# A change to a kernel

A Trainium2 kernel in raw Bass. Each change is traced through the code before it is run; then its result is given, and at the end why.

## The inputs

From the reference program:

~~~python
D_MODEL = 1024
BATCH = 1
SEQ = 2048
DEPTH = 1
HEAD_DIM = 64
N_HEADS = D_MODEL // HEAD_DIM
N_HEADS_A = N_HEADS // 2
N_KV_A = N_HEADS_A // 4
N_HEADS_B = N_HEADS - N_HEADS_A
N_KV_B = N_HEADS_B // 4
D_FF = 4 * D_MODEL
GRID_W = 64
BLOCK = 128
WINDOW = 128
N_BUCKETS = 32
MAX_DISTANCE = 128
ROPE_THETA = 10000.0
EPS = 1e-6
NEG_INF = -1e30
IN_WIDTHS = (N_HEADS_A * HEAD_DIM, N_KV_A * HEAD_DIM, N_KV_A * HEAD_DIM,
             N_HEADS_B * HEAD_DIM, N_KV_B * HEAD_DIM, N_KV_B * HEAD_DIM)
IN_TOTAL = sum(IN_WIDTHS)
kernel_name = "hybrid_axial_global_window_sink_encoder"
_drawn_inputs = setup_inputs
def setup_inputs(seed: int = 0) -> dict:
    key = jax.random.key(seed)
    ks = jax.random.split(key, 16)
    f32 = jnp.float32
    def gain(k, shape):
        return 1.0 + 0.02 * jax.random.normal(k, shape, f32)
    return {
        "x": jax.random.normal(ks[0], (BATCH, SEQ, D_MODEL), f32),
        "w_in": jax.random.normal(ks[1], (DEPTH, D_MODEL, IN_TOTAL), f32) * D_MODEL ** -0.5,
        "w_o": jax.random.normal(ks[2], (DEPTH, D_MODEL, D_MODEL), f32) * D_MODEL ** -0.5,
        "g_pre_mix": gain(ks[3], (DEPTH, D_MODEL)),
        "g_post_mix": gain(ks[4], (DEPTH, D_MODEL)),
        "q_norm_a": gain(ks[5], (DEPTH, HEAD_DIM)),
        "k_norm_a": gain(ks[6], (DEPTH, HEAD_DIM)),
        "sink_b": 0.5 * jax.random.normal(ks[7], (DEPTH, N_HEADS_B), f32),
        "rel_bias": 0.5 * jax.random.normal(ks[8], (N_BUCKETS, N_HEADS_B), f32),
        "g_pre_ffn": gain(ks[9], (DEPTH, D_MODEL)),
        "w_ffn_up": jax.random.normal(ks[10], (DEPTH, D_MODEL, D_FF), f32) * D_MODEL ** -0.5,
        "w_ffn_down": jax.random.normal(ks[11], (DEPTH, D_FF, D_MODEL), f32) * D_FF ** -0.5,
        "g_post_ffn": gain(ks[12], (DEPTH, D_MODEL)),
    }
def setup_inputs(seed=0):
    import zlib
    import numpy as np
    out = dict(_drawn_inputs(seed))
    spreads = {}
    factors = {'g_post_mix': 10.369,
     'q_norm_a': 8.0,
     'k_norm_a': 8.0,
     'sink_b': 64.0,
     'g_pre_ffn': 37.899,
     'g_post_ffn': 59.894}
    for name, (base, spread) in spreads.items():
        noise = np.random.default_rng([zlib.crc32(name.encode()), seed]).standard_normal(out[name].shape)
        drawn = base * np.exp(spread * noise) if base else spread * noise
        out[name] = __import__('jax').numpy.asarray(drawn.astype(out[name].dtype))
    for name, factor in factors.items():
        out[name] = (out[name] * factor).astype(out[name].dtype)
    return out
~~~

## The kernel

This version passes the check below. Parts that the changes do not touch are left out, as marked.

~~~python
from contextlib import ExitStack
import numpy as np
import concourse.bass as bass
from concourse import mybir
F32 = mybir.dt.float32
F32R = mybir.dt.float32r
ACT = mybir.ActivationFunctionType
ALU = mybir.AluOpType
AX = mybir.AxisListType.X
P = 128
D = 1024
SEQ = 2048
FF = 4 * D
HD = 64
HEADS = D // HD
NG = 2
GRP = 4
KT = D // P
NT = SEQ // P
IN_TOTAL = 1536
WINDOW = 128
SPAN = 3 * P
# ... lines 23 to 29 left out
QB = 512
NB = 512
FC = FF // P
CH = 512
NC = SEQ // CH
# ... lines 35 to 48 left out
def make_alloc(nc, ctx):
    def sb(name, shape, dt=F32):
        return ctx.enter_context(nc.sbuf_tensor(name, shape, dt))
    def ps(name, shape):
        return ctx.enter_context(nc.psum_tensor(name, shape, F32))
    def sem(name):
        return ctx.enter_context(nc.semaphore(name))
    return sb, ps, sem
# ... lines 57 to 60 left out
def project(nc, a, scratch):
    TURNED = 768 + P
    BLOCKS = 5
    with ExitStack() as ctx:
        sb, ps, sem = make_alloc(nc, ctx)
# ... lines 66 to 83 left out
        zero = rot[:, 0:NG]
# ... lines 85 to 97 left out
        v_out = flat[:, 20 * P:24 * P].rearrange("p (s g c) -> p s g c", s=2, g=NG)
# ... lines 99 to 101 left out
        def sem(name):
            scratch["early_sems"].append(ctx.enter_context(nc.semaphore(name)))
            return scratch["early_sems"][-1]
# ... lines 105 to 120 left out
        stored = [sem(f"stored{s}") for s in range(2)]
# ... lines 122 to 128 left out
        for g in range(NT // GRP):
            rows = [(4 * g + i, c) for i in range(GRP) for c in range(2)]
            blocks = [("block", BLOCKS * g + j) for j in range(BLOCKS)]
            uses += rows[0:6] + blocks + rows[6:] if g < NT // GRP - 1 else rows + blocks
        for i, use in enumerate(uses):
            bank_of[use] = i % 3
        def width(c):
            return slice(0, NB) if c == 0 else slice(NB, TURNED)
        def block_heads(j):
            return (scratch["q_t"], 8 + 2 * j, slice(HD, 2 * HD), slice(0, HD)) if j < 4 else (scratch["k_t"], NG, slice(0, HD), slice(HD, 2 * HD))
        block = ctx.enter_context(nc.Block())
        @block.sync
        def _(sp):
# ... lines 142 to 144 left out
            def load_w(k):
                if k >= 6:
                    sp.wait_ge(w_lo_made, k - 5)
                for to, of in ((slice(0, 768), slice(0, 768)), (slice(TURNED, IN_TOTAL), slice(768, 1408)), (slice(768, TURNED), slice(1408, IN_TOTAL))):
# ... lines 149 to 166 left out
            def store_turned(t):
# ... lines 168 to 170 left out
                sp.dma_start(k_cols[t][:, 0:NG], qk_t[:, s, 8:10]).then_inc(qk_stored[s], 16)
            def store_block(g, j):
                n = BLOCKS * g + j
                home, first, hi_rows, lo_rows = block_heads(j)
                cols = slice(g * NB, (g + 1) * NB)
                sp.wait_ge(local_lo_made, n + 1)
                for i in range(2):
                    half_rows = slice(i * HD, (i + 1) * HD)
# ... lines 179 to 194 left out
            for s in range(2):
                sp.wait_ge(qk_stored[s], 32 * (NT // 2))
                sp.wait_ge(stored[s], 16 * (NT // 2))
# ... lines 198 to 201 left out
        def _(act):
# ... lines 203 to 213 left out
            def evacuate(t, c):
                s = t % 2
                act.wait_ge(rows_done, 2 * t + c + 1)
                rows = pj[:, bank_of[t, c]]
                if c == 0:
                    at_least(act, head_var_made, t)
                    nc.scalar.activation(squares[:, 0:NB], rows, ACT.Square)
                    at_least(act, post_done, t - 1)
                    at_least(act, v_stored[s], 16 * (t // 2))
                else:
                    nc.scalar.activation(squares[:, NB:], rows[:, 0:P], ACT.Square)
                    at_least(act, stored[s], 16 * (t // 2))
                    nc.scalar.activation(v_out[:, s, :, 0:HD].bitcast(F32R), heads_view(rows[:, P:2 * P], NG), ACT.Copy)
                nc.scalar.activation(proj[:, s, width(c)], pj[:, bank_of[t, c], 0:width(c).stop - width(c).start], ACT.Copy).then_inc(evacuated, 1)
            def store_v(t):
                s = t % 2
                act.wait_ge(evacuated, 2 * t + 2)
                act.dma_start(scratch["v_win"][t + 1], heads_view(proj[:, s, 768:TURNED], NG)).then_inc(v_stored[s], 16)
            def store_global_v(t):
                s = t % 2
                act.wait_ge(v_made, t + 1)
                act.dma_start(scratch["v_glob"][t], v_out[:, s]).then_inc(stored[s], 16)
# ... lines 236 to 278 left out
        def _(pool):
# ... lines 280 to 296 left out
        def _(dve):
# ... lines 298 to 308 left out
            def xt_low(t):
                dve.wait_ge(xt_hi_made, t + 1)
                cols = slice(t % GRP * P, (t % GRP + 1) * P)
# ... lines 312 to 321 left out
            def head_roots(t):
# ... lines 323 to 328 left out
                nc.vector.tensor_tensor(v_out[:, s, :, HD:], heads_view(proj[:, s, 640:768], NG), v_out[:, s, :, 0:HD], ALU.subtract).then_inc(v_made, 1)
            def heads(t):
# ... lines 331 to 376 left out
            for t in range(NT):
# ... lines 378 to 381 left out
                heads(t)
# ... lines 383 to 391 left out
        def _(pe):
# ... lines 393 to 406 left out
            def step(t, c, k):
                cols = slice(t % GRP * P, (t % GRP + 1) * P)
# ... lines 409 to 417 left out
            def local_block(g, j):
# ... lines 419 to 421 left out
                cols = slice(TURNED + j * P, TURNED + (j + 1) * P)
# ... lines 423 to 467 left out
def local_queries(eng, scratch, tile, rows, n, landed):
    b, g = n // NG, n % NG
    heads = slice(8 + GRP * g, 8 + GRP * (g + 1))
    slot = tile[0:rows.stop - rows.start, n % 4]
    eng.dma_start(slot.bitcast(F32).rearrange("p (h c) -> p h c", h=GRP),
                  scratch["q_t"].rearrange("h p (t c) -> t p h c", c=P)[b][rows, heads]).then_inc(landed, 16)
def attend_global(nc, a, scratch):
    ITER = GRP * (SEQ // QB)
    TOTAL = NG * ITER
    UNITS = NT // 2
    HC = SEQ // QB
    QT = QB // P
    PAIRS = QT * SEQ // (2 * NB)
    LAG = 2
    SLOTS = 4
    QS = 4
    EARLY = 3
    BY_ADDS = UNITS - 1
    ADDS = BY_ADDS
    ONE_LOW, ONE_HIGH = HD, HD + 32
    with ExitStack() as ctx:
        sb, ps, _ = make_alloc(nc, ctx)
        def sem(name):
            scratch["early_sems"].append(ctx.enter_context(nc.semaphore(name)))
            return scratch["early_sems"][-1]
        kt = sb("kt", [P, NG, 2, SEQ], F32R)
        v = sb("v", [P, NT, NG, 2 * HD], F32R)
        v_one = sb("v_one", [P, NT, NG, 2 * HD], F32R)
        q_all = sb("q_all", [P, QS, QB], F32R)
        q_max = sb("q_max", [P, QS, QB], F32R)
        p_hi = sb("p_hi", [P, SLOTS, 2 * QB], F32R)
        p_lo = sb("p_lo", [P, SLOTS, 2 * QB], F32R)
        p_sum = sb("p_sum", [P, 2, 2 * QB])
        part_max = sb("part_max", [P, 2, QT, PAIRS // QT])
        row_max = sb("row_max", [P, 2, QT], F32R)
        o_a = sb("o_a", [P, 2, QB])
        o_b = sb("o_b", [P, 2, QB])
        o_down = sb("o_down", [P, 2, QB])
        o_half = sb("o_half", [P, QB])
        o_sum = sb("o_sum", [P, 2, QB])
        ones_high = sb("g_ones_high", [P, 2 * HD])
        ones_low = sb("g_ones_low", [P, 2 * HD], F32R)
        table = sb("table", [N_BUCKETS + 1, 8])
        onehot = sb("onehot", [N_BUCKETS + 1, 512])
        bias_row = sb("bias_row_sb", [8, 512])
        wkt, wq_all, wq_one = scratch["wkt"], scratch["wq_all"], scratch["wq_one"]
        s_ps = ps("s_ps", [P, 4, NB])
        m_ps = ps("m_ps", [P, 2, NB])
        oa_ps = ps("oa_ps", [P, NB])
# ... lines 517 to 520 left out
        row_stored, row_spread = sem("g_row_stored"), sem("g_row_spread")
        local_filled, local_loaded = sem("g_local_filled"), sem("g_local_loaded")
        k_loaded = [[sem(f"g_k_loaded{g}{c}") for c in range(2)] for g in range(NG)]
        k_low_loaded = [sem(f"g_k_low_loaded{g}") for g in range(NG)]
        v_loaded = [sem(f"g_v_loaded{g}") for g in range(NG)]
        v_copied = sem("g_v_copied")
        q_loaded = [sem(f"g_q_loaded{s}") for s in range(QS)]
        max_product, max_reduced = sem("g_max_product"), sem("g_max_reduced")
        max_ready = sem("g_max_ready")
        max_placed = [sem(f"g_max_placed{s}") for s in range(2)]
        scores_ready, p_hi_ready, probs_ready = sem("g_scores_ready"), sem("g_p_hi_ready"), sem("g_probs_ready")
        p_lo_ready, added = sem("g_p_lo_ready"), sem("g_added")
        high_used, low_used, sum_used = sem("g_high_used"), sem("g_low_used"), sem("g_sum_used")
        oa_kept, ob_kept = sem("g_oa_kept"), sem("g_ob_kept")
        shifted = [sem(f"g_shifted{s}") for s in range(2)]
        summed = sem("g_summed")
        den_stored = [sem(f"g_den_stored{s}") for s in range(2)]
        o_stored = [sem(f"g_o_stored{s}") for s in range(2)]
        def pair_of(n, u):
# ... lines 540 to 545 stand in the diff
            eng.dma_start(kt[0:HD, g, 1].bitcast(F32), scratch["k_t"][g, HD:2 * HD]).then_inc(k_low_loaded[g], 16)
        def load_v(eng, g):
            eng.dma_start(v[:, :, g].bitcast(F32), scratch["v_glob"][:, :, g].rearrange("t p c -> p t c")).then_inc(v_loaded[g], 16)
        block = ctx.enter_context(nc.Block())
        @block.sync
        def _(sp):
            def load_q(n):
                at_least(sp, scores_ready, UNITS * (n - QS + 1))
                sp.dma_start(q_all[:, n % QS].bitcast(F32), q_chunks[n // HC, n % HC]).then_inc(q_loaded[n % QS], 16)
                sp.dma_start(q_max[0:HD, n % QS].bitcast(F32), q_chunks[n // HC, n % HC, HD:2 * HD]).then_inc(q_loaded[n % QS], 16)
            def load_k(g):
                for c in range(2):
                    cols = slice(c * 2 * NB, (c + 1) * 2 * NB)
                    for half in (slice(0, HD), slice(HD, 2 * HD)):
                        sp.dma_start(kt[half, g, 0, cols].bitcast(F32), scratch["k_t"][g, 0:HD, cols]).then_inc(k_loaded[g][c], 16)
            def place_max(n):
                sp.wait_ge(max_ready, n + 1)
                for t in range(QT):
                    row = q_max[HD:HD + 1, n % QS, t * P:(t + 1) * P].bitcast(F32)
# ... lines 565 to 578 left out
            def load_local_keys(c):
                cols = slice(P + c * SEQ // 4, P + (c + 1) * SEQ // 4)
                from_cols = slice(c * SEQ // 4, (c + 1) * SEQ // 4)
                keys = scratch["k_t"].rearrange("g p n -> p g n")[:, NG:, from_cols]
                for half in (slice(0, HD), slice(HD, 2 * HD)):
                    sp.dma_start(wkt[half, :, 0, cols].bitcast(F32), keys[0:HD]).then_inc(local_loaded, 16)
                sp.dma_start(wkt[0:HD, :, 1, cols].bitcast(F32), keys[HD:]).then_inc(local_loaded, 16)
            load_q(0)
            load_k(0)
            load_q(1)
            load_q(2)
            place_max(0)
            for n in range(TOTAL):
                if n % ITER == 1 and n // ITER + 1 < NG:
                    load_k(n // ITER + 1)
                if n % ITER == 2 and n // ITER + 1 < NG:
                    load_k_low(sp, n // ITER + 1)
                    load_v(sp, n // ITER + 1)
                if TOTAL - 16 <= n < TOTAL - 12:
                    load_local_keys(n - TOTAL + 16)
# ... lines 599 to 604 stand in the diff
                    load_q(n + 3)
                if n > 0:
                    shift(n - 1)
                if n + 1 < TOTAL:
                    place_max(n + 1)
                if n == 1:
                    sp.wait_ge(row_ready, 1)
                    sp.dma_start(scratch["bias_row"], bias_row[:]).then_inc(row_stored, 16)
                if 4 <= n < 12:
                    sp.wait_ge(row_stored, 16)
                    sp.dma_start(scratch["bias"][n - 4], scratch["bias_row"][n - 4:n - 3].to_broadcast([P, 512])).then_inc(row_spread, 16)
                if n > 0:
                    store(n - 1)
            shift(TOTAL - 1)
# ... lines 619 to 626 stand in the diff
                sp.wait_ge(den_stored[s], 32 * (TOTAL // 2))
        @block.gpsimd
        def _(pool):
            nc.gpsimd.memset(table[N_BUCKETS:N_BUCKETS + 1], 1.0).then_inc(filled, 1)
            nc.gpsimd.memset(kt[HD:HD + 1, :, 1, :].bitcast(F32), -1.0).then_inc(filled, 1)
            pool.drain()
            nc.gpsimd.memset(v_one[:, :, :, HD:ONE_HIGH].bitcast(F32), 1.0)
            pool.drain()
            nc.gpsimd.memset(v_one[:, :, :, ONE_HIGH:].bitcast(F32), 0.0).then_inc(filled, 1)
            pool.drain()
            nc.gpsimd.memset(ones_high[:, 0:ONE_HIGH], 0.0)
            pool.drain()
            nc.gpsimd.memset(ones_high[:, ONE_HIGH:], 1.0)
            nc.gpsimd.memset(ones_low[:].bitcast(F32), 0.0)
            pool.drain()
            nc.gpsimd.memset(ones_low[:, ONE_LOW:ONE_HIGH].bitcast(F32), 1.0).then_inc(filled, 1)
            pool.drain()
            nc.gpsimd.memset(wkt[HD:HD + 1, :, 1].bitcast(F32), 0.0)
            nc.gpsimd.memset(wq_one[HD:HD + 1].bitcast(F32), 1.0)
            pool.drain()
            for end in (0, SEQ + P):
# ... lines 648 to 660 left out
            for n in range(TOTAL):
                s = n % 2
                for u in range(1, BY_ADDS):
# ... lines 664 to 666 left out
                    pool.wait_ge(p_hi_ready, UNITS * n + u + 1)
                    first = p_hi[:, (UNITS * n) % SLOTS].bitcast(F32) if u == 1 else p_sum[:, s]
                    nc.gpsimd.tensor_tensor(p_sum[:, s], first, p_hi[:, (UNITS * n + u) % SLOTS].bitcast(F32), ALU.add).then_inc(added, 1)
# ... lines 670 to 675 left out
        def _(act):
            def keep_a(n):
                s = n % 2
                act.wait_ge(high_used, UNITS * (n + 1))
# ... lines 680 to 682 left out
            def keep_b(n):
                s = n % 2
                act.wait_ge(low_used, UNITS * (n + 1))
# ... lines 686 to 688 left out
            def exponentials(n, u):
                at = UNITS * n + u
                slot = at % SLOTS
                scored = s_ps[:, 2 * (u % 2):2 * (u % 2) + 2].rearrange("p b c -> p (b c)")
                act.wait_ge(scores_ready, at + 1)
                at_least(act, high_used, at - SLOTS + 1)
                before = at - SLOTS
                if at >= SLOTS and before % UNITS < BY_ADDS:
                    act.wait_ge(added, ADDS * (before // UNITS) + max(before % UNITS, 1))
                nc.scalar.activation(p_hi[:, slot], scored, ACT.Exp).then_inc(p_hi_ready, 1)
                nc.scalar.activation(scored, scored, ACT.Exp).then_inc(probs_ready, 1)
            def copy_v(g):
                act.wait_ge(v_loaded[g], 16)
                nc.scalar.activation(v_one[:, :, g, 0:HD], v[:, :, g, 0:HD].bitcast(F32), ACT.Copy).then_inc(v_copied, 1)
# ... lines 703 to 708 left out
            for n in range(TOTAL):
                for u in range(UNITS):
                    if u == 4 and n % ITER == ITER - 2 and n // ITER + 1 < NG:
                        copy_v(n // ITER + 1)
# ... lines 713 to 723 left out
        def _(dve):
# ... lines 725 to 733 left out
            def low(n, u):
                at = UNITS * n + u
# ... lines 736 to 747 left out
            for n in range(TOTAL):
                for u in range(UNITS):
                    if n > 0 or u > 0:
                        low(n if u else n - 1, (u - 1) % UNITS)
# ... lines 752 to 754 left out
            low(TOTAL - 1, UNITS - 1)
        @block.tensor
        def _(pe):
            def max_products(n, m):
# ... lines 759 to 761 left out
                pe.wait_ge(k_loaded[n // ITER][m % (PAIRS // QT)], 32)
# ... lines 763 to 768 left out
                for e in range(2):
                    last = nc.tensor.matmul(bank[:, e], q_all[:, n % QS, t * P:(t + 1) * P],
                                            kt[:, n // ITER, 0, (c + e) * NB:(c + e + 1) * NB], start=True, stop=True)
                last.then_inc(max_product, 1)
            def scores(n, u):
                at = UNITS * n + u
                g = n // ITER
# ... lines 776 to 782 left out
                for e in range(2):
                    keys = slice((2 * u + e) * P, (2 * u + e + 1) * P)
                    bank = s_ps[:, 2 * (u % 2) + e]
                    nc.tensor.matmul(bank, kt[:, g, 0, keys], q_all[:, n % QS], start=True, stop=False)
                    last = nc.tensor.matmul(bank, kt[0:HD + 1, g, 1, keys], q_max[0:HD + 1, n % QS], start=False, stop=True)
                last.then_inc(scores_ready, 1)
            def weigh(n, u):
                at = UNITS * n + u
                g = n // ITER
                slot = at % SLOTS
                pe.wait_ge(p_hi_ready, at + 1)
                if u == 0 and n % ITER == 0:
# ... lines 795 to 798 left out
                for e in range(2):
                    last = nc.tensor.matmul(oa_ps[:], v[:, 2 * u + e, g], p_hi[:, slot, e * QB:(e + 1) * QB],
                                            start=(u == 0 and e == 0), stop=(u == UNITS - 1 and e == 1))
# ... lines 802 to 807 left out
                for e in range(2):
                    last = nc.tensor.matmul(ob_ps[:], v_one[:, 2 * u + e, g], p_lo[:, slot, e * QB:(e + 1) * QB],
                                            start=(u == 0 and e == 0), stop=(u == UNITS - 1 and e == 1))
# ... lines 811 to 823 left out
            for n in range(TOTAL):
                for u in range(UNITS):
                    at = UNITS * n + u
# ... lines 827 to 830 left out
                    if at >= LAG:
                        weigh((at - LAG) // UNITS, (at - LAG) % UNITS)
                    if u == 4 and n > 0:
                        total(n - 1, False)
            for u in range(UNITS - LAG, UNITS):
                weigh(TOTAL - 1, u)
            pe.wait_ge(ob_kept, TOTAL)
            total(TOTAL - 1, True)
def sum_and_scale_loads(eng, scratch, t, s, landed):
    sums = scratch["o_t"].rearrange("(j e) p (t c) -> t e p j c", e=2, c=P)
    for e in range(2):
        eng.dma_start(scratch["sums"][e * HD:(e + 1) * HD, s], sums[t, e]).then_inc(landed, 16)
    for part in range(2):
        rows = scratch["rden"][part].rearrange("(j e) (t c) -> t e j c", e=2, c=P)
        eng.dma_start(scratch["rd"][part * HD:(part + 1) * HD:32, s].bitcast(F32), rows[t]).then_inc(landed, 16)
def attend_window(nc, a, scratch):
    TOTAL = NT * NG
    QS = 4
    SB = 3
    with ExitStack() as ctx:
        sb, ps, sem = make_alloc(nc, ctx)
# ... lines 852 to 858 stand in the diff
        minus_one = sb("w_minus_one", [P, GRP])
        row_max = sb("w_row_max", [P, 2, GRP])
        neg_max = sb("w_neg_max", [P, 2, GRP])
        sums = sb("w_sums", [P, 2, GRP])
        sink_gap = sb("w_sink_gap", [P, 2, GRP])
        sink_exp = sb("w_sink_exp", [P, 2, GRP])
        den = sb("w_g_den", [P, 2, P])
        den_sum = sb("w_g_den_sum", [P, P])
        rden_all = sb("w_g_rden", [P, P])
        rden_hi = sb("w_g_rden_hi", [P, P], F32R)
# ... lines 869 to 875 stand in the diff
        o = room[:, 2 * GRP * P:2 * GRP * (P + HD)].rearrange("p (s h c) -> p s h c", s=2, h=GRP)
        ta_ps = ps("w_ta", [P, GRP, P])
# ... lines 878 to 884 stand in the diff
        fold_made = sem("w_fold_made")
        den_loaded, den_inverted, rden_stored = sem("w_den_loaded"), sem("w_den_inverted"), sem("w_rden_stored")
        scores_done, biased, max_ready = sem("w_scores_done"), sem("w_biased"), sem("w_max_ready")
# ... lines 888 to 896 stand in the diff
        v_spans = [bass.AP(tensor=v_rows.tensor, offset=v_rows.offset + g * HD,
                           ap=[[P * NG * HD, NT], [NG * HD, P], [P * NG * HD, 3], [1, HD]]) for g in range(NG)]
        block = ctx.enter_context(nc.Block())
        @block.sync
        def _(sp):
            def load_q(n):
                at_least(sp, scores_done, GRP * (n - QS + 1))
                for tile, part in ((q_all, slice(0, 2 * HD)), (q_one, slice(HD, 2 * HD))):
                    local_queries(sp, scratch, tile, part, n, q_loaded[n % QS])
# ... lines 906 to 914 stand in the diff
                sp.dma_start(den[:, j], scratch["den"][j].rearrange("n (t q) -> (n t) q", q=P)).then_inc(den_loaded, 16)
            def store(n, b, g):
                sp.wait_ge(o_ready, n + 1)
                cols = slice(GRP * HD * g, GRP * HD * (g + 1))
                sp.dma_start(scratch["mix"][b][:, cols], o[:, g].rearrange("p h c -> p (h c)")).then_inc(stored[g], 16)
            def step(n, g, b):
                if n > 0 and n + 3 < TOTAL:
                    load_q(n + 3)
                if 0 < n < TOTAL - 1:
                    load_v(n + 1)
                if n == 6:
                    sp.wait_ge(den_inverted, 1)
                    for part, tile in enumerate((rden_hi, rden_lo)):
                        sp.dma_start(scratch["rden"][part].rearrange("h (t q) -> (h t) q", q=P), tile[:].bitcast(F32)).then_inc(rden_stored, 16)
                if 8 <= n < 8 + KT:
                    sp.dma_start(scratch["w_o_raw"][:, n - 8], w_o_tiles[n - 8]).then_inc(ahead_loaded, 16)
                if n == 18:
                    sp.wait_ge(rd_filled, 1)
                    sp.wait_ge(rden_stored, 32)
                    for t in range(2):
                        sum_and_scale_loads(sp, scratch, t, t, ahead_loaded)
                if not (isinstance(n, int) and n < 4):
                    store(n - 4, b - 2, g)
            every(sp, NT, step)
            for n in range(TOTAL - 4, TOTAL):
                store(n, n // NG, n % NG)
                if n == TOTAL - 3:
                    for g in range(NG):
# ... lines 943 to 950 stand in the diff
            nc.gpsimd.memset(one[:], 1.0)
            nc.gpsimd.memset(minus_one[:], -1.0)
            pool.drain()
            def gap(n, s):
                pool.wait_ge(max_ready, n + 1)
                at_least(pool, sink_ready, n - 1)
                nc.gpsimd.tensor_tensor(sink_gap[:, s], sink[:, GRP * s:GRP * (s + 1)], neg_max[:, s], ALU.add).then_inc(gap_ready, 1)
            def denominator(n, s):
                at_least(pool, rden_ready, n)
                pool.wait_ge(sink_ready, n + 1)
                nc.gpsimd.tensor_tensor(total[:], sums[:, s], sink_exp[:, s], ALU.add)
                pool.drain()
                at_least(pool, o_ready, n - 1)
                nc.gpsimd.tensor_tensor(rden[:, s], total[:], minus_one[:], ALU.pow).then_inc(rden_ready, 1)
            def split_v(n, s, b):
                pool.wait_ge(v_loaded[s], 16 * (b + 1))
                at_least(pool, weighed, n - 1)
                nc.gpsimd.tensor_tensor(v[:, s, :, 0:HD], v_in[:, s], spread(one[:].unsqueeze(2), [P, SPAN // P, HD]), ALU.mult)
                pool.drain()
# ... lines 970 to 990 left out
        def _(act):
            def exponentials(n, s):
                act.wait_ge(max_ready, n + 1)
                at_least(act, rden_ready, n - 1)
                for h in range(GRP):
                    nc.scalar.activation(probs[:, s, h], probs[:, s, h], ACT.Exp, bias=neg_max[:, s, h:h + 1],
# ... lines 997 to 1000 left out
                act.wait_ge(p_turned, n + 1)
                at_least(act, weighed, n - 1)
                nc.scalar.activation(pt_hi[:, s], pt_ps[:], ACT.Copy).then_inc(pt_hi_made, 1)
            def keep_o(n, s):
                act.wait_ge(weighed, n + 1)
                at_least(act, o_turned, n - 1)
                nc.scalar.activation(ot[:, s], o_ps[:], ACT.Copy).then_inc(ot_ready, 1)
            exponentials(0, 0)
            def step(n, s, b):
                if not (isinstance(n, int) and n < 2):
                    keep_o(n - 2, s)
                high(n, s)
                if not known(n, TOTAL - 1):
                    exponentials(n + 1, 1 - s)
            every(act, NT, step)
            keep_o(TOTAL - 2, 0)
            keep_o(TOTAL - 1, 1)
        @block.vector
# ... lines 1019 to 1026 stand in the diff
                    nc.vector.tensor_tensor_reduce(probs[:, s, h], s_ps[:, (GRP * n + h) % SB, 0:SPAN], bias[:, head], 1.0,
                                                   sink[:, head:head + 1], ALU.add, ALU.max, row_max[:, s, h:h + 1]).then_inc(biased, 1)
                dve.drain()
                nc.vector.tensor_scalar(neg_max[:, s], row_max[:, s], -1.0, None, ALU.mult).then_inc(max_ready, 1)
            def low(n, s):
                dve.wait_ge(pt_hi_made, n + 1)
                at_least(dve, weighed, n - 1)
                nc.vector.tensor_tensor(pt_lo[:, s], pt_ps[:], pt_hi[:, s].bitcast(F32), ALU.subtract).then_inc(pt_lo_made, 1)
            def finish(n, s, b):
                dve.wait_ge(o_turned, n + 1)
                dve.wait_ge(rden_ready, n + 1)
                at_least(dve, stored[s], 16 * b)
                nc.vector.tensor_tensor(o[:, s], ta_ps[:, :, 0:HD], spread(rden[:, s].unsqueeze(2), [P, GRP, HD]),
                                        ALU.mult).then_inc(o_ready, 1)
            def invert_denominators():
                dve.wait_ge(den_loaded, 32)
                nc.vector.tensor_tensor(den_sum[:], den[:, 0], den[:, 1], ALU.add)
                dve.drain()
                nc.vector.reciprocal(rden_all[:], den_sum[:])
# ... lines 1046 to 1063 left out
        def _(pe):
            def scores(n, s, b, h):
# ... lines 1066 to 1068 left out
                keys = bass.ds(b * P, SPAN)
                qs = slice(h * P, (h + 1) * P)
                nc.tensor.matmul(s_ps[:, (GRP * n + h) % SB, 0:SPAN], q_all[:, n % QS, qs], kt[:, s, 0, keys], start=True, stop=False)
                nc.tensor.matmul(s_ps[:, (GRP * n + h) % SB, 0:SPAN], q_one[0:HD + 1, n % QS, qs], kt[0:HD + 1, s, 1, keys], start=False, stop=True).then_inc(scores_done, 1)
# ... lines 1073 to 1117 left out
def mix_heads(nc, a, scratch):
    with ExitStack() as ctx:
        sb, ps, sem = make_alloc(nc, ctx)
        split_w = scratch["wide"][:].rearrange("p (c e k n) -> p c e k n", c=2, e=2, k=KT)
        w_hi, w_lo = split_w[:, :, 0], split_w[:, :, 1]
        w_raw, heads, sums, rd, pick = (scratch[name] for name in ("w_o_raw", "heads", "sums", "rd", "pick"))
# ... lines 1124 to 1161 left out
        t_hi = scratch["wide"][:].rearrange("p (o k n) -> p o k n", o=8, n=NB)
# ... lines 1163 to 1168 left out
        def _(sp):
            def load_x(t):
                at_least(sp, x1_made, t)
                sp.dma_start(x_in[:], x_tiles[t]).then_inc(x_loaded, 16)
            sp.dma_start(g_post[:], a["g_post_mix"].to_broadcast([P, D])).then_inc(const_in, 16)
            sp.dma_start(g_ffn[:], a["g_pre_ffn"].to_broadcast([P, D])).then_inc(const_in, 16)
            load_x(0)
            def store_x1(t, s):
                sp.wait_ge(x1_made, t + 1)
                sp.dma_start(scratch["x1"][t], x1[:, s]).then_inc(x1_stored[s], 16)
            def store_h(i):
                s = i % 2
                sp.wait_ge(t_made, i + 1)
                blocks = (h[:, s, 0, 0:KT // 2], t_out[:, 1], h[:, s, 0, KT // 2:], h[:, s, 1, 0:KT // 2], t_out[:, 0],
                          t_out[:, 2], h[:, s, 1, KT // 2:])
                for o in range(7) if i < NT // 2 - 1 else (1, 3, 4, 5):
                    to = t_first[:, i, o] if i < NT // 4 else t_tiles[i - NT // 4, o]
                    sp.dma_start(to, blocks[o]).then_inc(h_stored[s], 16)
            def tile(t, s, p):
                if t % 2 == 1 and t > 1:
# ... lines 1189 to 1194 stand in the diff
            every(sp, NT // 2, tile)
            store_h(NT // 2 - 1)
            sp.wait_ge(up_loaded, 16)
            for s in range(2):
                sp.wait_ge(x1_stored[s], 16 * (NT // 2))
                sp.wait_ge(h_stored[s], 112 * (NT // 4))
        @block.gpsimd
        def _(pool):
            for done in scratch["early_sems"]:
                pool.sem_clear(done)
            nc.gpsimd.memset(half[:], -0.5)
            pool.drain()
            def inverse_root(out, value, made, ready, t):
                pool.wait_ge(made, t + 1)
                nc.gpsimd.tensor_tensor(out, value, half[:], ALU.pow).then_inc(ready, 1)
            def tile(t, s, p):
                if not (isinstance(t, int) and t == 0):
                    inverse_root(rstd1[:, 1 - s:2 - s], var1[:, 1 - s:2 - s], var1_made, rstd1_ready, t - 1)
                at_least(pool, y_made, t - 1)
                inverse_root(rstd[:, s:s + 1], var[:, s:s + 1], var_made, rstd_ready, t)
            every(pool, NT // 2, tile)
            inverse_root(rstd1[:, 1:2], var1[:, 1:2], var1_made, rstd1_ready, NT - 1)
        @block.scalar
# ... lines 1218 to 1223 stand in the diff
            def heads_high(t, s):
                act.wait_ge(heads_turned, t + 1)
                at_least(act, proj_done, 2 * (t - 1))
                nc.scalar.activation(ht_hi[:, s, KT // 2:], ht[:], ACT.Copy)
                act.wait_ge(hn_made, t + 1)
                nc.scalar.activation(ht_hi[:, s, 0:KT // 2], sums[:, s], ACT.Copy).then_inc(ht_hi_made, 1)
            def keep_h(t):
                act.wait_ge(xn_turned, t + 1)
                at_least(act, h_stored[t // 2 % 2], 112 * (t // 4))
                nc.scalar.activation(h[:, t // 2 % 2, t % 2], xt[:], ACT.Copy).then_inc(h_kept, 1)
            def square(t, s, c):
                act.drain()
                at_least(act, var_made, t - 1)
                act.wait_ge(proj_done, 2 * t + c + 1)
                at_least(act, x1_stored[s], 16 * (t // 2))
                at_least(act, xn_made, t - 1)
                if t < 2:
                    act.wait_ge(w_lo_made, KT)
                nc.scalar.activation(x1[:, s, c * NB:(c + 1) * NB], pj[:, s, c], ACT.Square, accum_out=ss[:, s, c:c + 1]).then_inc(squared, 1)
# ... lines 1243 to 1282 left out
        def _(dve):
# ... lines 1284 to 1343 left out
        def _(pe):
# ... lines 1345 to 1349 left out
            def turn_heads(t, s, p):
                at_least(pe, heads_loaded[s], 16 * p)
                at_least(pe, ht_lo_made, t)
                for k in range(KT // 2):
                    last = nc.tensor.transpose(ht[:, k], heads[:, s, k * P:(k + 1) * P], ident[:])
# ... lines 1355 to 1396 left out
def ffn_up(nc, a, scratch, sem, pr):
    PAIRS = FC // 2
    GROUPS = 2
    TOTAL = GROUPS * PAIRS
# ... lines 1401 to 1405 left out
    with ExitStack() as ctx:
        sb, _, _ = make_alloc(nc, ctx)
        t_hi = scratch["wide"][:].rearrange("p (o k n) -> p o k n", o=8, n=NB)
# ... lines 1409 to 1648 left out
def ffn_down(nc, a, scratch, out, sem, pr, up):
    HK = FC // 2
    TILES = SEQ // (2 * P)
    P1, P2, P5, P6, P7, P3, P4 = range(7)
    TOTAL = 7 * HK
# ... lines 1654 to 1661 left out
    with ExitStack() as ctx:
        sb, _, _ = make_alloc(nc, ctx)
# ... lines 1664 to 1676 left out
        rows = sb("d_rows", [P, 2, TILES, 2, NB])
# ... lines 1678 to 1694 left out
        c11, c12, c21, c22 = (rows[:, c, :, h] for c in range(2) for h in range(2))
        UNITS = up["units"]
# ... lines 1697 to 1699 left out
        def parts(n):
            p, k = n // HK, 2 * (n % HK)
            even, odd = w_tiles[k], w_tiles[k + 1]
            return {P1: ((0, even[:, 0]),), P2: ((0, odd[:, 0]),), P5: ((slice(0, 2), even),), P6: ((0, odd[:, 1]),),
                    P7: ((0, odd[:, 1]), (1, even[:, 1])), P3: ((slice(0, 2), odd),), P4: ()}[p]
# ... lines 1705 to 1721 left out
        def load(sp, n):
            if n < SLOTS:
                sp.wait_ge(products, 7 * (UNITS - 1) + n + 1)
# ... lines 1725 to 1728 left out
            if n < HK:
                sp.wait_ge(up["s_stored"][n % 2], 48 * (UNITS // 2 if n >= HK - 2 else UNITS // 2 - 1))
            if n == HK:
                for s in range(2):
                    sp.wait_ge(up["s_stored"][s], 48 * (UNITS // 2))
            if n == P5 * HK:
                sp.wait_ge(up["a_sums_stored"], 64 * UNITS)
            sp.dma_start(s_lo[:, n % SLOTS].bitcast(F32), scratch["act"][n // HK, n % HK]).then_inc(s_loaded[n % SLOTS], 16)
        def high(act, n):
# ... lines 1738 to 1744 left out
            if n < SLOTS:
                act.wait_ge(products, 7 * (UNITS - 1) + 2 + n // 2)
# ... lines 1747 to 1756 left out
        def on_sync(sp):
# ... lines 1758 to 1760 left out
            def store(i):
                sp.wait_ge(out_made, i + 1)
                sp.dma_start(out_tiles[2 * (i % TILES) + i // TILES], rows[:, i // TILES, i % TILES]).then_inc(out_stored, 16)
            for n in range(1, TOTAL):
                if n + RAW < TOTAL:
                    load(sp, n + RAW)
                if n == SLOTS:
                    sp.wait_ge(products, 7 * UNITS)
# ... lines 1769 to 1780 left out
        def on_gpsimd(pool):
            pool.wait_ge(products, 7 * UNITS)
# ... lines 1783 to 1788 left out
        def on_scalar(act):
# ... lines 1790 to 1792 left out
            def square(c, t, h):
                act.drain()
                return nc.scalar.activation(junk[:], rows[:, c, t, h], ACT.Square, accum_out=ss[:, c, t, h:h + 1])
# ... lines 1796 to 1815 left out
        def on_vector(dve):
# ... lines 1817 to 1847 left out
            def finish(c, t, h, value):
# ... lines 1849 to 1851 left out
                return nc.vector.scalar_tensor_tensor(out=rows[:, c, t, h], in0=value, scalar=rstd[:, c, t:t + 1],
                                                      in1=x1[:, i % XS, h], op0=ALU.mult, op1=ALU.add)
            for n in range(TOTAL):
# ... lines 1855 to 1873 left out
                if n // HK == P4 and 1 <= t <= TILES:
                    nc.vector.drain()
                    finish(0, t - 1, slice(0, 2), rows[:, 0, t - 1]).then_inc(out_made, 1)
# ... lines 1877 to 1887 left out
        def on_tensor(pe):
            def tile(n, t):
                p, k, s = n // HK, n % HK, n % SLOTS
                if n == 0:
                    free = (("act_made", 4 * (UNITS - 1)), ("p1_kept", UNITS), ("u2_made", UNITS), ("u3_made", UNITS),
                            *(("act_made", 4 * (UNITS - 1) + c + 1) for c in range(4)))
# ... lines 1894 to 1899 left out
                cols = slice(t * P, (t + 1) * P)
# ... lines 1901 to 1921 left out
        def _(sp):
# ... lines 1923 to 1925 left out
        def _(pool):
# ... lines 1927 to 1929 left out
        def _(act):
# ... lines 1931 to 1933 left out
        def _(dve):
# ... lines 1935 to 1937 left out
        def _(pe):
            up["tensor"](pe, first)
            on_tensor(pe)
def build(nc, a, out, kind="Internal"):
    def dram(name, shape):
        return nc.dram_tensor(name, shape, F32, kind=kind).ap()
    scratch = {
        "early_sems": [],
        "q_t": dram("q_turned", [HEADS, P, SEQ]),
        "k_t": dram("k_turned", [2 * NG, P, SEQ]),
        "bias": dram("bias_rows", [8, P, 512]),
        "bias_row": dram("bias_row", [8, 512]),
        "v_glob": dram("v_glob", [NT, P, NG, 2 * HD]),
        "o_t": dram("o_turned", [HEADS // 2, HD, SEQ]),
        "den": dram("den", [2, HEADS // 2 * SEQ // QB, QB]),
        "rden": dram("rden", [2, HEADS // 2, SEQ]),
        "v_win": dram("v_win", [NT + 2, P, NG, HD]),
        "mix": dram("mix", [NT, P, HEADS // 2 * HD]),
        "x1": dram("x1", [NT, P, D]),
        "t": dram("h_blocks", [7, P, KT // 2, NB]),
# ... lines 1958 to 1964 stand in the diff
        with ExitStack() as through:
            sb, _, _ = make_alloc(nc, through)
            scratch["t_first"] = sb("u_t_lo", [P, 7, KT // 2, NB], F32R)
            scratch["up_first"] = sb("u_w_first", [P, KT, 2 * P])
            shared = scratch["t_first"][:].rearrange("p o k n -> p (o k n)")
            keys, queries = 4 * (SEQ + 2 * P), 4 * GRP * P
            scratch["wkt"] = shared[:, 0:keys].rearrange("p (g e n) -> p g e n", g=NG, e=2)
            scratch["wq_all"] = shared[:, keys:keys + queries].rearrange("p (s n) -> p s n", s=4)
            scratch["wq_one"] = shared[:, keys + queries:keys + 2 * queries].rearrange("p (s n) -> p s n", s=4)
            attend_global(nc, a, scratch)
            scratch["wide"] = sb("wide", [P, 8 * KT // 2 * NB], F32R)
            with ExitStack() as ahead:
                sb, _, _ = make_alloc(nc, ahead)
                scratch["w_o_raw"] = sb("wo_raw", [P, KT, D])
                scratch["heads"] = sb("m_heads", [P, 2, D // 2])
                scratch["sums"] = sb("m_sums", [P, 2, KT // 2, P])
                scratch["rd"] = sb("m_rd", [P, 2, KT // 2, P], F32R)
                scratch["pick"] = sb("m_pick", [P, P], F32R)
                attend_window(nc, a, scratch)
                mix_heads(nc, a, scratch)
            _, ps, sem = make_alloc(nc, whole)
            pr = ps("f_pr", [P, 8, NB])
            up = ffn_up(nc, a, scratch, sem, pr)
        ffn_down(nc, a, scratch, out, sem, pr, up)
def host_constants():
    freqs = np.float32(ROPE_THETA) ** (-np.arange(16, dtype=np.float32) / np.float32(16))
    pos = np.arange(SEQ)
    ang = np.stack([(pos // GRID_W).astype(np.float32)[:, None] * freqs, (pos % GRID_W).astype(np.float32)[:, None] * freqs], 1)
    c, s = np.cos(ang).astype(np.float32), np.sin(ang).astype(np.float32)
    cos = np.stack([c, c], 2).reshape(SEQ, HD)
    sin = np.stack([-s, s], 2).reshape(SEQ, HD)
    rel = np.arange(512) - 255
# ... lines 1997 to 2014 left out
def kernel(**inputs):
# ... lines 2016 to 2019 left out
    out = nc.dram_tensor("out", (1, SEQ, D), F32, kind="ExternalOutput").ap()
# ... lines 2021 to 2023 left out
~~~

## The check

Each version is built for the chip and then run in the instruction-level simulator with its race detector on. The run must end, and the outputs must be finite and agree with the reference within bounds. A version can fail by a data race, a semaphore race, a deadlock, NaN or inf, wrong values, a read of memory that it has not written, or a refusal by the build. The simulator fills memory that was never written with NaN and refuses most reads of bytes that still belong to an earlier tile.

## Change 1, to the kernel above

~~~diff
--- before.py
+++ after.py
@@ -540,6 +540,9 @@
             return n + (2 if u >= UNITS - EARLY else 1), (u + EARLY) % UNITS
         def first_bank(m):
             return (m_ps, s_ps[:, 0:2], s_ps[:, 2:4])[m % 3][:, 0:2]
+        rows = scratch["bias"]
+        bias_tiles = bass.AP(tensor=rows.tensor, offset=rows.offset + P - 1, ap=[[511, P], [P * 512, 8], [1, SPAN]])
+        window_bias = kt[:, 0].rearrange("p e n -> p (e n)")[:, 0:8 * SPAN].rearrange("p (h n) -> p h n", h=8)
         q_chunks = scratch["q_t"].rearrange("h p (c q) -> h c p q", q=QB)
         o_chunks = scratch["o_t"].rearrange("h p (c q) -> h c p q", q=QB)
         def load_k_low(eng, g):
@@ -599,6 +602,10 @@
                 if TOTAL - 12 <= n < TOTAL - 8:
                     for tile, rows in ((wq_all, slice(0, 2 * HD)), (wq_one, slice(HD, 2 * HD))):
                         local_queries(sp, scratch, tile, rows, n - TOTAL + 12, local_loaded)
+                if n == TOTAL - 7:
+                    sp.wait_ge(row_spread, 16 * 8)
+                    sp.wait_ge(scores_ready, UNITS * ITER)
+                    sp.dma_start(window_bias.bitcast(F32), bias_tiles).then_inc(local_loaded, 16)
                 if n == TOTAL - 8:
                     sp.dma_start(scratch["sink"][:], a["sink_b"].to_broadcast([P, 8])).then_inc(local_loaded, 16)
                 if n + 3 < TOTAL:
@@ -619,8 +626,7 @@
             store(TOTAL - 1)
             sp.wait_ge(ob_kept, TOTAL + 1)
             sp.dma_start(scratch["den"][1, TOTAL - 1:TOTAL], o_b[ONE_HIGH:ONE_HIGH + 1, TOTAL % 2]).then_inc(den_stored[TOTAL % 2], 16)
-            sp.wait_ge(row_spread, 16 * 8)
-            sp.wait_ge(local_loaded, 16 * (4 * 3 + 4 * 2 + 1))
+            sp.wait_ge(local_loaded, 16 * (4 * 3 + 4 * 2 + 2))
             sp.wait_ge(local_filled, 2)
             for s in range(2):
                 sp.wait_ge(o_stored[s], 16 * (TOTAL // 2))
@@ -852,7 +858,7 @@
         kt, q_all, q_one, ident, sink = (scratch[name] for name in ("wkt", "wq_all", "wq_one", "ident", "sink"))
         v_in = sb("wv_in", [P, 2, SPAN // P, HD])
         v = sb("wv", [P, 2, SPAN // P, 2 * HD], F32R)
-        bias = sb("bias", [P, 8, SPAN])
+        bias = scratch["wide"][:, 0:8 * SPAN].bitcast(F32).rearrange("p (h n) -> p h n", h=8)
         fold = sb("w_fold", [P, HD])
         probs = sb("wprobs", [P, 2, GRP, SPAN])
         one = sb("w_one", [P, 1])
@@ -869,7 +875,7 @@
         rden_lo = sb("w_g_rden_lo", [P, P], F32R)
         total = sb("w_den", [P, GRP])
         rden = sb("w_rden", [P, 2, GRP])
-        turned = scratch["wide"][:, 0:4 * 3 * GRP * P].rearrange("p (e s k c) -> p e s k c", e=2, s=2, k=3)
+        turned = scratch["wide"][:, 8 * SPAN:8 * SPAN + 4 * 3 * GRP * P].rearrange("p (e s k c) -> p e s k c", e=2, s=2, k=3)
         pt_hi, pt_lo = turned[:, 0], turned[:, 1]
         room = scratch["up_first"][:].rearrange("p k c -> p (k c)")
         ot = room[:, 0:2 * GRP * P].rearrange("p (s n) -> p s n", s=2)
@@ -878,7 +884,6 @@
         pt_ps = ps("w_ptp", [P, 3, NB])
         s_ps = ps("w_s", [P, SB, NB])
         o_ps = ps("w_o", [P, NB])
-        bias_in = [sem(f"w_bias_in{g}") for g in range(NG)]
         q_loaded = [sem(f"w_q_loaded{s}") for s in range(QS)]
         v_loaded = [sem(f"w_v_loaded{s}") for s in range(2)]
         v_split = sem("w_v_split")
@@ -888,9 +893,7 @@
         exps_done, gap_ready, sink_ready, rden_ready = sem("w_exps_done"), sem("w_gap_ready"), sem("w_sink_ready"), sem("w_rden_ready")
         p_turned, pt_hi_made, pt_lo_made = sem("w_p_turned"), sem("w_pt_hi_made"), sem("w_pt_lo_made")
         weighed, ot_ready, o_turned, o_ready = sem("w_weighed"), sem("w_ot_ready"), sem("w_o_turned"), sem("w_o_ready")
-        stored = [sem(f"w_stored{s}") for s in range(2)]
-        rows = scratch["bias"]
-        bias_tiles = bass.AP(tensor=rows.tensor, offset=rows.offset + P - 1, ap=[[511, P], [P * 512, 8], [1, SPAN]])
+        stored = scratch["heads_stored"]
         v_rows = scratch["v_win"]
         w_o_tiles = a["w_o"].rearrange("l (k p) n -> (l k) p n", p=P)
         ahead_loaded, rd_filled = sem("w_ahead_loaded"), sem("w_rd_filled")
@@ -906,9 +909,6 @@
             def load_v(n):
                 at_least(sp, v_split, n - 1)
                 sp.dma_start(v_in[:, n % NG], v_spans[n % NG][n // NG]).then_inc(v_loaded[n % NG], 16)
-            for g in range(NG):
-                heads = slice(GRP * g, GRP * (g + 1))
-                sp.dma_start(bias[:, heads], bias_tiles[:, heads]).then_inc(bias_in[g], 16)
             load_v(0)
             load_v(1)
             for j in range(2):
@@ -943,8 +943,6 @@
                         sp.wait_ge(stored[g], 16 * (NT - 2))
                     for t in range(2):
                         sp.dma_start(scratch["heads"][:, t], scratch["mix"][t]).then_inc(ahead_loaded, 16)
-            for g in range(NG):
-                sp.wait_ge(stored[g], 16 * NT)
             sp.wait_ge(ahead_loaded, 16 * (KT + 2 + 2 * 4))
         @block.gpsimd
         def _(pool):
@@ -1019,8 +1017,6 @@
         def _(dve):
             def bias_and_max(n, s):
                 at_least(dve, p_turned, n - 1)
-                if n < NG:
-                    dve.wait_ge(bias_in[n], 16)
                 for h in range(GRP):
                     head = GRP * s + h
                     dve.wait_ge(scores_done, GRP * n + h + 1)
@@ -1189,6 +1185,8 @@
                     store_h(t // 2 - 1)
                 store_x1(t, s)
                 if t == NT // 2:
+                    for g in range(NG):
+                        sp.wait_ge(scratch["heads_stored"][g], 16 * NT)
                     sp.dma_start(scratch["up_first"][:], a["w_ffn_up"].rearrange("l (k p) (m c) -> (l m) p k c", p=P, c=2 * P)[0]).then_inc(up_loaded, 16)
                 if not known(t, NT - 1):
                     load_x(t + 1)
@@ -1218,6 +1216,9 @@
         def _(act):
             def load_heads(t, s):
                 at_least(act, heads_turned, t - 1)
+                if t >= NT - 2:
+                    for g in range(NG):
+                        act.wait_ge(scratch["heads_stored"][g], 16 * NT)
                 act.dma_start(heads[:, s], scratch["mix"][t]).then_inc(heads_loaded[s], 16)
                 at_least(act, ht_lo_made, t - 1)
                 sum_and_scale_loads(act, scratch, t, s, sums_loaded[s])
@@ -1958,7 +1959,8 @@
         "act": dram("act_blocks", [7, FC // 2, P, 2 * NB]),
     }
     with ExitStack() as whole:
-        sb, _, _ = make_alloc(nc, whole)
+        sb, _, sem = make_alloc(nc, whole)
+        scratch["heads_stored"] = [sem(f"w_stored{s}") for s in range(NG)]
         scratch["ident"] = sb("ident", [P, P])
         scratch["sink"] = sb("sink", [P, 8])
         project(nc, a, scratch)
~~~

### Trace

1. The hunks, in order.
- Hunk 1: names `rows`, `bias_tiles` and `window_bias` in `attend_global`. The last is a view of `kt[:, 0]`.
- Hunk 2: one sync DMA at `n == TOTAL - 7` from DRAM `bias` into `window_bias`, behind waits on `row_spread` and `scores_ready`; it increments `local_loaded`.
- Hunk 3: the final `local_loaded` count rises by one DMA; the closing `row_spread` wait goes.
- Hunk 4: `bias` in `attend_window` becomes a view of `wide[:, 0:8 * SPAN]`.
- Hunk 5: `turned` moves up by `8 * SPAN` in `wide`.
- Hunks 6 and 7: `bias_in` and the old `bias_tiles` go; `stored` becomes `scratch["heads_stored"]`.
- Hunks 8 to 10: the bias loads, the closing `stored` waits and the `bias_in` waits go.
- Hunks 11 and 12: `mix_heads` waits on `heads_stored` before the `up_first` load and before the last two head loads.
- Hunk 13: the two `w_stored` semaphores are made in `whole`.

2. Shapes of hunk 1. `kt` is [128, 2, 2, 2048], so `kt[:, 0]` flattens to 4096 elements; 8 * 384 = 3072 fit. They cover all of `e = 0` and the first 1024 columns of `e = 1`. The source pattern `[[511, P], [P * 512, 8], [1, SPAN]]` gives 128 x 8 x 384, equal to the destination. Its largest offset is 127 + 127*511 + 7*65536 + 383 = 524159, below 8*128*512 = 524288. Both sides are viewed as F32, so this HWDGE DMA does not cast. The nested `for tile, rows in` binds its own `rows` inside the sync function, after `bias_tiles` was built. Shapes and names close.

3. Does the DMA overwrite keys still in use? ITER = 4 * 4 = 16, TOTAL = 32 and UNITS = 8. At n = 25 sync waits for `scores_ready` at 128, the last scores of n = 15, which ends group 0. Those matmuls read `kt[:, g, 0, keys]` and `kt[0:HD + 1, g, 1, keys]` with g = 0. The maximum products of a chunk precede its scores through `max_ready` and `place_max`. Later trips use g = 1, and `load_k(1)` and `load_k_low(sp, 1)` write `kt[..., 1, ...]`. The Trainium skill's tensor-engine page has matmuls complete in program order, so earlier reads are finished at 128. This closes on `sp.wait_ge(scores_ready, UNITS * ITER)`.

4. Is the DRAM source complete? The eight spreads are issued at n = 4 to 11, each adding 16 to `row_spread`. The wait at n = 25 is for 128, the full count, so no partial sum meets it. The removed final wait is implied by this one.

5. Can the wait at n = 25 deadlock sync? Group 0's scores need queries and maxima up to n = 15, and sync issued those loads by trip 14. Nothing for n <= 15 depends on a later sync instruction. No cycle follows.

6. The final `local_loaded` count: `load_local_keys` runs at n = 16 to 19 with three DMAs each, 12. `local_queries` runs at n = 20 to 23 with two each, 8. The sink at n = 24 is one and the bias at n = 25 is one. That is 22, and 4*3 + 4*2 + 2 = 22. The wait demands all of it, so the bias has landed before sync leaves the block.

7. The window's layout in `wide`: `bias` takes columns 0 to 3071; `turned` takes 4*3*4*128 = 6144 columns, 3072 to 9215. `wide` has 8*4*512 = 16384. No overlap and no overrun; the old 12 KiB `bias` tensor is freed. `mix_heads` writes its `w_hi` and `w_lo` over `wide` only in its own later block.

8. Who writes `wide[:, 0:3072]` before the DVE reads it? The reader is `nc.vector.tensor_tensor_reduce(probs[:, s, h], s_ps[...], bias[:, head], ...)`, first at n = 0, h = 0. The old writer, `sp.dma_start(bias[:, heads], bias_tiles[:, heads])`, is deleted. No printed line in `attend_window` writes that part of `wide`. The only candidate is the hunk 2 DMA, which writes `kt`.

9. Are these the same bytes? `kt` is the first tensor entered in `attend_global`'s own stack, after `t_first` and `up_first`. `wide` is made right after `attend_global` returns, when that stack has been unwound. With a stack allocator both start at the same address, so columns 0 to 3071 match numerically. The change relies on this.

10. Is a read under the new name accepted? `kt` was closed when its `ExitStack` ended, and `wide` is a different tensor opened later. Its first 3072 columns were never written as `wide`; what they hold is the earlier tensor's data. The check states that the simulator refuses most reads of bytes that still belong to an earlier tile. By contrast, `wkt`, `wq_all` and `wq_one` cross the phase boundary as views of the still-open `t_first`, and `ident` and `sink` are opened in `whole`. Only the bias crosses through a closed tensor. Ordering does not mend that, since the wait in step 6 orders the write but changes no owner. This suspicion stays open as a finding; if the checker tracked addresses alone, the values would be right.

11. The moved `stored` semaphores. Each g gets NT = 16 stores, final value 256. `finish` waits `at_least(dve, stored[s], 16 * b)` before producing the next output, so the next store on that semaphore waits for the full earlier count. The remaining sync wait for 16 * 14 covers tiles 0 to 13. In `mix_heads` head tiles 14 and 15 wait for 256 on both semaphores: `if t >= NT - 2`. Tiles 0 and 1 were prefetched. No mix row is read early.

12. Could the last window stores still read `o` while `up_first` is overwritten? `o` lies in `room`, a view of `up_first`. The sync load at t = 8 now waits for both semaphores at 256. It closes there.

13. Is `t >= NT - 2` legal on `t`? The same engine's `square` tests `if t < 2`, and sync tests `t == NT // 2`. The body of `every` is left out; those tests indicate Python integers. The semaphores are made once in `whole` and are not appended to `early_sems`, so the pool's `sem_clear` loop does not touch them. Net semaphore use does not grow.

14. Weighing. Counts, overwrites and the delayed store waits all close. The first problem met is the DVE's first bias read in `attend_window`: it reads `wide` columns that only the closed `kt` had written. It lies on every schedule. The forecast is a refused read of another tile's bytes, with the remaining doubt being whether the simulator's ownership record covers two tensors at one address.

Verdict before the run: it reads memory that it has not written, or goes out of bounds (chance of passing: 36 in 100).

### Result

The version read memory that it had not written, or went out of bounds.

~~~text
RuntimeError: Attempt to read data for sbuf tensor wide (id: 52) accessed memory that's potentially conflicting with
  - kt (line 51, 
~~~

## Trying a fix

Step 10 found this fault. The message, cut after "line 51,", names a read of `wide` (id: 52) against `kt`; line 51 is the `nc.sbuf_tensor` call. A repair can keep one tensor open from the bias DMA to its readers, without enlarging `attend_global`.

~~~diff
--- before.py
+++ after.py
@@ -491,7 +491,8 @@
             scratch["early_sems"].append(ctx.enter_context(nc.semaphore(name)))
             return scratch["early_sems"][-1]
-        kt = sb("kt", [P, NG, 2, SEQ], F32R)
-        v = sb("v", [P, NT, NG, 2 * HD], F32R)
-        v_one = sb("v_one", [P, NT, NG, 2 * HD], F32R)
+        k_end, v_end = NG * 2 * SEQ, NG * 2 * SEQ + NT * NG * 2 * HD
+        kt = scratch["wide"][:, 0:k_end].rearrange("p (g e n) -> p g e n", g=NG, e=2)
+        v = scratch["wide"][:, k_end:v_end].rearrange("p (t g c) -> p t g c", t=NT, g=NG)
+        v_one = scratch["wide"][:, v_end:v_end + NT * NG * 2 * HD].rearrange("p (t g c) -> p t g c", t=NT, g=NG)
         q_all = sb("q_all", [P, QS, QB], F32R)
         q_max = sb("q_max", [P, QS, QB], F32R)
@@ -1974,6 +1975,6 @@
             scratch["wq_all"] = shared[:, keys:keys + queries].rearrange("p (s n) -> p s n", s=4)
             scratch["wq_one"] = shared[:, keys + queries:keys + 2 * queries].rearrange("p (s n) -> p s n", s=4)
+            scratch["wide"] = sb("wide", [P, 8 * KT // 2 * NB], F32R)
             attend_global(nc, a, scratch)
-            scratch["wide"] = sb("wide", [P, 8 * KT // 2 * NB], F32R)
             with ExitStack() as ahead:
                 sb, _, _ = make_alloc(nc, ahead)
~~~

The DMA and the bias reads now both name `wide`, open throughout. `kt`, `v` and `v_one` need 8192 + 4096 + 4096 = 16384 columns, exactly its size, so the space total stays. The first 3072 columns hold the bias, and `turned` starts after them. The remaining risks are a left-out line that needs a tensor handle instead of a view, and a fault hidden in the moved store waits. Both look smaller than the gain. Chance of passing: 84 in 100.

The patched version passed the check.

The run confirms that the patched version passes; it was not run on a chip. No run tested the two edits apart. The patch cures the fault: the writing view and the reading view now belong to one open tensor. It adds no wait and gives up no part of the change, only the separate tensors `kt`, `v` and `v_one`. If `kt` and `wide` already shared a start in the failing version, the bias keeps its addresses and its waits; what the patch then adds is that the shared bytes follow from the code instead of from the allocator. Making `kt` alone a view would leave 8192 columns of `wide` as added space in `attend_global`.

## Why change 1 failed

The deciding rule is the check's own: most reads, under another tensor, of bytes that still belong to an earlier tensor are refused. Before the change `bias` was a tensor of its own in `attend_window`. Two loads filled it there, and the vector engine waited on `bias_in`, so writer and reader used one open tensor.

On a chip the failing version would likely read the right values (not run): the write is waited for through `local_loaded`, and `kt` and `wide` would share a start if the allocator works as a stack. The printed code does not show the allocator; the message shows only a conflict.

The trace in hindsight. The forecast was right, and step 10 decided it. The result settles its open doubt: the simulator tracks owners, not addresses alone. The patched version passed with the moved `w_stored` waits of steps 11 to 13 as they were, so the check found no second fault there.

Step 13's "Net semaphore use does not grow" holds for the number made, which falls by two, but is false for the number live in each phase. The two `bias_in` semaphores vanish only from the window phase, while the two `w_stored` ones, now made in `whole`, are also live during `project`, `attend_global`, `mix_heads`, `ffn_up` and `ffn_down`, two more in each. Step 13 also inferred Python integers with the body of `every` left out. Step 9 guessed the allocator; the message confirms an overlap, not equal starts. Step 7's claim about `mix_heads` rests partly on left-out lines. The other counts, 128, 22, 9215 and 256, recount correctly.

To carry over. When a change hands data to a later phase through SBUF, check that the writer and the reader use views of one tensor that stays open across both phases; this simulator refuses most reads of the closed tensor's data through a tensor opened later at a matching address, unless the later tensor has first been written there.
